# A change to a kernel

A Trainium2 kernel in raw Bass for eight cores. Each change is traced through the code before it is run; then its result is given, and at the end why.

## The inputs

From the reference program:

~~~python
D_MODEL = 1024
BATCH = 8
SEQ = 4096
DEPTH = 2
DEC_BATCH = 4
DEC_SEQ = 4096
PAST_LEN = 128
CHUNK = 128
A_HEADS = 4
A_HEAD_DIM = 128
A_WIDTH = A_HEADS * A_HEAD_DIM
B_WINDOWS = (2, 4, 8, 16)
B_GROUPS = len(B_WINDOWS)
B_GROUP_DIM = 128
B_WIDTH = B_GROUPS * B_GROUP_DIM
AB_IN = 2 * A_WIDTH + B_WIDTH
AB_OUT = A_WIDTH + B_WIDTH
C_WIDTH = D_MODEL
CONV_W = 3
D_FF = -(-8 * D_MODEL // (3 * 256)) * 256
N_AB_LAYERS = (DEPTH + 1) // 2
N_C_LAYERS = DEPTH // 2
EPS = 1e-6
kernel_name = "hybrid_gmlp_pool_shortconv_encoder"
def setup_inputs(seed: int = 0) -> dict:
    key = jax.random.key(seed)
    ks = jax.random.split(key, 17)
    f32 = jnp.float32
    nrm = lambda k, shape, scale: jax.random.normal(k, shape, f32) * scale
    return {
        "x_prompt": jax.random.normal(ks[0], (BATCH, SEQ, D_MODEL), f32),
        "x_sample": jax.random.normal(ks[1], (DEC_BATCH, DEC_SEQ, D_MODEL), f32),
        "norm_g": 1.0 + nrm(ks[2], (DEPTH, 4, D_MODEL), 0.02),
        "ab_w_in": nrm(ks[3], (N_AB_LAYERS, D_MODEL, AB_IN), D_MODEL ** -0.5),
        "ab_v_norm_g": 1.0 + nrm(ks[4], (N_AB_LAYERS, A_WIDTH), 0.02),
        "ab_w_spatial": nrm(ks[5], (N_AB_LAYERS, A_HEADS, CHUNK, CHUNK), CHUNK ** -0.5),
        "ab_b_spatial": 1.0 + nrm(ks[6], (N_AB_LAYERS, A_HEADS, CHUNK), 0.02),
        "ab_w_pool": nrm(ks[7], (N_AB_LAYERS, B_GROUPS, B_GROUP_DIM, B_GROUP_DIM), B_GROUP_DIM ** -0.5),
        "ab_pool_scale": 1.0 + nrm(ks[8], (N_AB_LAYERS, B_WIDTH), 0.02),
        "ab_w_out": nrm(ks[9], (N_AB_LAYERS, AB_OUT, D_MODEL), AB_OUT ** -0.5),
        "c_w_in": nrm(ks[10], (N_C_LAYERS, D_MODEL, 3 * C_WIDTH), D_MODEL ** -0.5),
        "c_conv_w": nrm(ks[11], (N_C_LAYERS, CONV_W, C_WIDTH), CONV_W ** -0.5),
        "c_w_out": nrm(ks[12], (N_C_LAYERS, C_WIDTH, D_MODEL), C_WIDTH ** -0.5),
        "ffn_w_gate": nrm(ks[13], (DEPTH, D_MODEL, D_FF), D_MODEL ** -0.5),
        "ffn_w_up": nrm(ks[14], (DEPTH, D_MODEL, D_FF), D_MODEL ** -0.5),
        "ffn_w_down": nrm(ks[15], (DEPTH, D_FF, D_MODEL), D_FF ** -0.5),
    }
~~~

## The kernel

This version passes the check below. Parts that the changes do not touch are left out, as marked.

~~~python
import contextlib
import numpy as np
import concourse.bass as bass
import concourse.mybir as mybir
from concourse.bass_utils import run_bass_kernel_spmd
F32 = mybir.dt.float32
BF16 = mybir.dt.bfloat16
AF = mybir.ActivationFunctionType
ALU = mybir.AluOpType
D = 1024
SEQ = 4096
DFF = 2816
NFF = 22
EPS = 1e-6
N_CORES = 8
FULL_TILES = [512] * 8
PART_TILES = [384, 512, 384, 384, 384]
TILE_T = FULL_TILES + PART_TILES
NT = len(TILE_T)
HALO_TILE = 8
SEG_FIRST = (0, 8)
SEG_LAST = (7, 12)
def tile_width(t):
    return TILE_T[t] + (160 if t == HALO_TILE else 16)
ZC0, UC0, VC0, O0, FF0, DN0, CC0, O1, FF1, DN1 = 0, 2, 4, 6, 10, 32, 40, 48, 52, 74
NSLAB = 82
SLAB_COLS = [2048] * 10 + [2048] * 22 + [2816] * 8 + [3072] * 8 + [2048] * 4 + [2048] * 22 + [2816] * 8
SLAB_OFF = [0]
# ... lines 29 to 34 stand in the diff
    k = w.shape[0]
    sub = w[:, cols].reshape(k // 128, 128, len(cols))
    return np.ascontiguousarray(sub.transpose(1, 0, 2)).reshape(128, -1)
# ... lines 38 to 41 left out
    for lo in (1024, 1280):
        parts.append(_pack_k(w_in, ar(lo, lo + 256)))
    for lo in (0, 256):
# ... lines 45 to 70 left out
C_CW = 68
# ... lines 72 to 113 left out
class Sig:
    def __init__(self, step=1):
        self.sem, self.step, self.count, self.value = None, step, 0, {}
    def tick(self, *key):
        self.count += self.step
        self.value[key] = self.count
        return self.step
    def at(self, *key):
        return self.value.get(key, 1)
    def has(self, *key):
        return key in self.value
class Count:
    def then_inc(self, sem, by):
        return self
    def wait_ge(self, sem, value):
        return self
# ... lines 130 to 133 left out
def advance(steps, k):
    for _ in range(k):
        if next(steps, "end") == "end":
            return
def finish_steps(steps):
    for _ in steps:
        pass
SIG_NAMES = ("group", "evac", "rstd", "square", "vn", "tap0", "fold", "xg", "sqsum", "scaled", "resid", "pooled",
             "stats", "shift", "mixed", "gated", "ffh", "cvprod", "conv1", "conv2", "convd", "edge", "cast", "setup",
# ... lines 143 to 149 stand in the diff
N1_SUMS = {(0, 0): 11, (0, 1): 13, (1, 0): 16, (1, 1): 18}
N1_PAIRS = [8, 9, 10, 11, 13, 14, 15, 16]
CHAIN_AT, PRE_SUMS, PRE_ROOT, XN_AT, XG_AT = 8, (15, 19), 19, 19, 21
# ... lines 153 to 178 left out
def build_nc():
    nc = bass.Bass("TRN2", target_bir_lowering=False)
    xin = [nc.dram_tensor(f"xin{t}", [128, 8 * tile_width(t)], F32, kind="ExternalInput").ap() for t in range(NT)]
# ... lines 182 to 185 left out
    ice_d = nc.dram_tensor("ice", [128, NT * 64], F32, kind="ExternalInput").ap()
    wbf = nc.dram_tensor("wbf", [SLAB_OFF[-1]], BF16).ap()
    width = lambda t: TILE_T[t] + int(t == HALO_TILE)
    x1d = [nc.dram_tensor(f"x1d{t}", [128, 8, width(t)], F32).ap() for t in range(NT)]
    x3d = [nc.dram_tensor(f"x3d{t}", [128, 8, TILE_T[t]], F32).ap() for t in range(NT)]
    g3d = [nc.dram_tensor(f"g3d{t}", [128, 8, TILE_T[t]], BF16).ap() for t in range(NT)]
    h0d = [nc.dram_tensor(f"h0d{t}", [128, NFF, width(t)], BF16).ap() for t in range(NT)]
    es = contextlib.ExitStack()
    def sb(name, shape, dt):
        return es.enter_context(nc.sbuf_tensor(name, shape, dt))
    with es:
        XW = 544
        XA = [sb(f"XA{s}", [128, 8, XW], F32) for s in range(2)]
        X2 = sb("X2", [128, 8, 512], F32)
        X = [XA[0], XA[1], X2]
# ... lines 201 to 212 stand in the diff
        TT = [sb(f"TT{r}", [128, 512], F32) for r in range(2)]
        CST = sb("CST", [128, NCST], F32)
        WSPB = sb("WSPB", [128, NWSP], BF16)
        ICE = [sb(f"ICE{i}", [128, 64], F32) for i in range(2)]
        ONES = sb("ONES", [128, 128], BF16)
        RS1 = sb("RS1", [128, XW], F32)
# ... lines 219 to 221 left out
        SQP = sb("SQP", [128, 8, 512], BF16)
# ... lines 223 to 227 left out
        EC = [sb(f"EC{s}", [128, 8, 6], F32) for s in range(2)]
        PL = [sb(f"PL{s}", [128, 8], F32) for s in range(2)]
        TMP = sb("TMP", [128, 5, 8], F32)
# ... lines 231 to 235 left out
        (group, evac, rstd, square, vn, tap0, fold, xg_ready, sqsum, scaled, resid, pooled, stats, shift, mixed, gated,
         ffh, cvprod, conv1, conv2, convd, edge, cast, setup, pedge, ends, pconst, ppart, pleft,
         halocol) = (S[name] for name in SIG_NAMES)
        dma_sem = lambda name: es.enter_context(nc.semaphore(name))
        cst_in, wsp_in = dma_sem("cst_in"), dma_sem("wsp_in")
        ice_in = [dma_sem(f"ice{i}") for i in range(2)]
        x_in = [[dma_sem(f"xi{a}{c}") for c in range(8)] for a in range(2)]
# ... lines 243 to 251 stand in the diff
        ring_in = [dma_sem(f"rg{i}") for i in range(NRS)]
        stage_in = [dma_sem(f"st{i}") for i in range(4)]
        wb_out = [dma_sem(f"wb{i}") for i in range(4)]
        cast_dma = [dma_sem(f"cv{g}") for g in range(len(CAST_GROUPS))]
        Hc = [ARENA[:, k * 256:(k + 1) * 256].bitcast(BF16) for k in range(NFF)]
        Zt = ARENA[:, 0:2304].rearrange("p (g w) -> p g w", g=4)
# ... lines 258 to 265 left out
        HPART = (0, 6, 12, 17, NFF)
# ... lines 267 to 271 left out
        CW = lambda k, c: CST[:, C_CW + k * 8 + c: C_CW + k * 8 + c + 1]
        CW8 = lambda k: CST[:, C_CW + k * 8: C_CW + k * 8 + 8]
        BSR = lambda h, n: CST[:, C_BS + 128 * h:C_BS + 128 * h + 128].unsqueeze(1).broadcast_to([128, n, 128])
        MASK = [CST[:, C_MASK + k:C_MASK + k + 1] for k in range(2)]
        nchunk = lambda t: TILE_T[t] // 128 + int(t == HALO_TILE)
        zparts = lambda t: [(0, TILE_T[t] + (32 if t == HALO_TILE else 16))] if TILE_T[t] < 500 else [(0, 264), (264, 528)]
# ... lines 278 to 297 stand in the diff
        n_first = [k for k in range(len(USES)) if first[k]]
        store_no = {USES[k][0]: i for i, k in enumerate(n_first)}
        stage_of, stage_uses = {}, [0] * 4
        rot = 0
        for k in n_first:
            cols = SLAB_COLS[USES[k][0]]
# ... lines 304 to 310 left out
        last_staged = (n_first[-1], 1)
# ... lines 312 to 327 left out
        def tensor_program(pe):
# ... lines 329 to 361 left out
            def post_sum(k, t, q):
                sums(SQ, q, oute(k, t), POST, post_freed[0], ("post", k, t))
                if q == 1:
                    post_freed[0] = ("post", k, t)
# ... lines 366 to 369 left out
            def zvu(n):
# ... lines 371 to 383 left out
                T = TILE_T[n]
# ... lines 385 to 422 left out
                                pe.wait_ge(xg_ready.sem, xg_ready.at("pre", 1, c, kc))
# ... lines 424 to 427 left out
            def mix(n):
                T = TILE_T[n]
# ... lines 430 to 442 left out
            def out_group(k, t, i, s3, col, nk, rhs):
                b = bank(("o", k, t, i), evac, "id", k, t, i)
                Te = oute(k, t)
                for kc in range(nk):
                    if i == 0:
                        if k == 0:
                            if kc < 4:
                                pe.wait_ge(pooled.sem, pooled.at(t, kc))
                                if pedge.has(t, kc):
                                    pe.wait_ge(pedge.sem, pedge.at(t, kc))
                            else:
                                pe.wait_ge(gated.sem, gated.at(t, kc - 4))
# ... lines 455 to 463 stand in the diff
                        else:
                            pe.wait_ge(ffh.sem, ffh.at(1, t, kc))
                    ins = pe.matmul(PS[:, b, 0:Te], s3[:, kc, col:col + 128], rhs(kc), start=kc == 0, stop=kc == nk - 1)
                ins.then_inc(group.sem, group.tick("o", k, t, i))
            def out(k, t):
                Te = oute(k, t)
                for i in range(8):
                    if k in (0, 2):
                        if i % 2 == 0:
                            s3 = slab_ready((O0 if k == 0 else O1) + i // 2, t).rearrange("p (k c) -> p k c", k=8)
                        if k == 0:
                            out_group(k, t, i, s3, i % 2 * 128, 8,
                                      lambda kc: Rt[:, kc, 0:Te] if kc < 4 else AB[kc - 4][:, 0:Te])
                        else:
                            out_group(k, t, i, s3, i % 2 * 128, 8, lambda kc: CB[t % 2][:, kc, 0:Te])
# ... lines 479 to 485 stand in the diff
                Te = width(t) if l == 0 else TILE_T[t]
                xg = XG[1 + t % 2] if l == 0 else XG[2 - 2 * (t % 2)]
                for f in range(NFF):
# ... lines 489 to 497 stand in the diff
                                            start=kc == 0, stop=kc == 7)
                        ins.then_inc(group.sem, group.tick("gp"[u], l, t, f))
# ... lines 500 to 513 left out
            def fold_pool():
                for s in range(4):
                    k = use_of[O0 + s, 0]
                    s3 = place[k].rearrange("p (k c) -> p k c", k=8)
                    pe.wait_ge(cast.sem, cast.at(k, 1))
# ... lines 519 to 561 left out
            for i, _ in enumerate(out(2, LAST)):
                if i == 0:
                    post_sum(2, LAST - 1, 1)
                if i == 7:
                    pre_sum(2, LAST - 1, 0)
                    pre_sum(2, LAST - 1, 1)
# ... lines 568 to 573 stand in the diff
                finish_steps(out(3, n))
            post_sum(3, LAST, 1)
        def scalar_program(act):
# ... lines 577 to 584 left out
            def root(out, src, n, key):
                act.activation(out=out, in_=src, func=AF.Ln, scale=1.0, bias=EPS).then_inc(rstd.sem, rstd.tick("ln", *key))
                act.wait_ge(rstd.sem, rstd.at("ln", *key))
                act.activation(out=out, in_=out, func=AF.Exp, scale=-0.5, bias=0.0).then_inc(rstd.sem, rstd.tick(*key))
            def n1(t):
                HW = tile_width(t) // 2
                for h in range(2):
                    sl = slice(h * HW, h * HW + HW)
                    for c in range(8):
                        if h == 0:
                            act.wait_ge(x_in[t % 2][c], 16 * (t // 2 + 1))
                        s = sq_slot(SQ, c, ("n1", t, h))
                        act.activation(out=s[:, 0:HW], in_=XA[t % 2][:, c, sl], func=AF.Square, scale=1.0, bias=0.0).then_inc(
# ... lines 598 to 604 left out
            def zvu(n):
                T = TILE_T[n]
# ... lines 607 to 614 left out
                for j in range(4):
# ... lines 616 to 619 left out
                    last = n != HALO_TILE and j % 2 == 1
# ... lines 621 to 672 left out
                        act.wait_ge(ends.sem, ends.at("ec", c, k - 2))
                    elif c > 0:
                        act.wait_ge(ends.sem, ends.at("ec", c - 1, 7))
# ... lines 676 to 717 left out
                        square.sem, square.tick("pre", k, t, c))
# ... lines 719 to 723 left out
                    act.wait_ge(xg_ready.sem, xg_ready.at("pre", *r2_last[0], 7))
# ... lines 725 to 739 left out
                            act.wait_ge(ends.sem, ends.at("ec", LAST, 7))
# ... lines 741 to 785 left out
            def conv_and_out(n):
                key = (1, n) if n < NT else (2, LAST - 2)
                ci = cin(n - 1, range(8))
# ... lines 789 to 841 left out
        def vector_program(dve):
# ... lines 843 to 854 left out
            def xn_out(t):
                W = tile_width(t)
# ... lines 857 to 870 left out
            def pool(n):
                T = TILE_T[n]
# ... lines 873 to 892 left out
                for g in range(4):
                    src = Pt if g % 2 == 0 else Qt
# ... lines 895 to 926 left out
            def mix(n):
                T = TILE_T[n]
                nj = T // 128
                for h in range(4):
# ... lines 931 to 940 left out
                    if n == HALO_TILE:
                        dve.scalar_tensor_tensor(out=fb[:, T:T + 1], in0=PS[:, b, T:T + 1], scalar=gv,
                                                 in1=CST[:, C_BSH + h:C_BSH + h + 1], op0=ALU.mult, op1=ALU.add).then_inc(
# ... lines 944 to 946 left out
                    if h == 0:
                        dve.wait_ge(pooled.sem, pooled.at(n, 3))
                        if pedge.has(n, 3):
                            dve.wait_ge(pedge.sem, pedge.at(n, 3))
                    dve.tensor_tensor(out=AB[h][:, 0:Te], in0=fb[:, 0:Te], in1=H[:, h, 0:Te], op=ALU.mult).then_inc(
                        gated.sem, gated.tick(n, h))
                    yield
            def scale(k, t, c):
# ... lines 955 to 958 left out
                dve.tensor_tensor(out=H[:, c, 0:Te], in0=H[:, c, 0:Te], in1=R1[:, 0:Te], op=ALU.mult).then_inc(
                    scaled.sem, scaled.tick(k, t, c))
            def add(k, t, c):
                Te = oute(k, t)
                dve.wait_ge(scaled.sem, scaled.at(k, t, c))
                if k == 0 and t == HALO_TILE and c == 0:
                    dve.tensor_copy(out=XA[t % 2][:, :, 8 + Te - 1:8 + Te], in_=XA[t % 2][:, :, Te + 23:Te + 24]).then_inc(
                        halocol.sem, halocol.tick(t))
# ... lines 967 to 974 stand in the diff
                pre = quads(SQP, ("pre", k, t), oute(k, t)) if k < 3 else iter(())
                for c in range(9):
# ... lines 977 to 986 left out
            def xg_out(k, t):
                Te = oute(k, t)
                xg = XG[1 + t % 2] if k == 0 else XG[0] if k == 1 else XG[1]
                for c in range(8):
                    if c == 0:
                        dve.wait_ge(rstd.sem, rstd.at("pre", k, t))
                        if k == 0 and t >= 2:
                            dve.wait_ge(group.sem, group.at("p", 0, t - 2, NFF - 1))
                        elif k == 1:
                            dve.wait_ge(group.sem, group.at("c", t - 1, 7, 0) if t else group.at("vlast", LAST))
                        elif k == 2 and t == 0:
                            dve.wait_ge(group.sem, group.at("p", 0, LAST, NFF - 1))
# ... lines 999 to 1002 left out
                                                 xg_ready.sem, xg_ready.tick("pre", k, t, c))
# ... lines 1004 to 1023 left out
            def cin(c, chunks):
                T, Te = TILE_T[c], width(c)
                last = chunks[-1]
                for k in [*chunks, last + 1]:
                    if k <= last:
# ... lines 1029 to 1033 left out
                            dve.wait_ge(ends.sem, ends.at("ec", c, k - 2))
                        elif c > 0:
                            dve.wait_ge(ends.sem, ends.at("ec", c - 1, 7))
                        dve.tensor_tensor(out=TT[r][:, 0:Te], in0=PS[:, bank_of.get(("c", c, k, 2), 2), 0:Te],
                                          in1=GC[:, 0:Te], op=ALU.mult).then_inc(cvprod.sem, cvprod.tick(c, k))
                        yield
                    if k > chunks[0]:
# ... lines 1041 to 1043 left out
                        dve.scalar_tensor_tensor(out=CV[r][:, 1:T - 1], in0=TT[r][:, 1:T - 1], scalar=CW(1, d),
                                                 in1=CV[r][:, 1:T - 1], op0=ALU.mult, op1=ALU.add).then_inc(
# ... lines 1046 to 1048 left out
                        dve.scalar_tensor_tensor(out=CV[r][:, 1:T - 1], in0=TT[r][:, 2:T], scalar=CW(2, d),
                                                 in1=CV[r][:, 1:T - 1], op0=ALU.mult, op1=ALU.add).then_inc(
# ... lines 1051 to 1054 left out
                        if d == 0:
                            if c >= 2:
                                dve.wait_ge(group.sem, group.at("o", 2, c - 2, 7))
                            elif c == 0:
                                dve.wait_ge(group.sem, group.at("o", 0, LAST, 7))
                            else:
                                for h in range(4):
                                    dve.wait_ge(h_out[h], 16 * h_stores(h, LAST))
# ... lines 1063 to 1081 stand in the diff
                    k = n_first[cast_done[0]]
                    if before[k] is not None:
                        dve.wait_ge(group.sem, group.at(*USES[before[k]][1]))
                        if first[before[k]]:
                            m = store_no[USES[before[k]][0]]
                            dve.wait_ge(wb_out[m % 4], 16 * (m // 4 + 1))
                    npc = stage_of[k, 0][3]
                    for i in range(npc):
                        h, m, w, _ = stage_of[k, i]
                        dve.wait_ge(stage_in[h], 16 * m)
                        dve.tensor_copy(out=place[k][:, i * w:i * w + w], in_=STG[h][:, 0:w]).then_inc(
                            cast.sem, cast.tick(k, i))
# ... lines 1094 to 1100 left out
            for n in range(NT + 1):
                fs = ffn(0, n - 1) if n > 0 else iter(range(NFF))
                if n < NT:
# ... lines 1104 to 1113 left out
                    pre, xg = quads(SQP, ("pre", 0, n), width(n)), xg_out(0, n)
# ... lines 1115 to 1117 left out
                for f, _ in enumerate(fs, OUT_AT):
# ... lines 1119 to 1127 left out
                    if f in (XN_AT, XN_AT + 1):
                        advance(xn, 4)
                    if n < NT and f == XG_AT:
                        finish_steps(xg)
            def conv_and_out(n):
                key = (1, n) if n < NT else (2, LAST - 2)
# ... lines 1134 to 1147 stand in the diff
                finish_steps(xg_out(*key))
            for n in range(NT):
                post = quads(SQ, ("post", 1, n), width(n))
# ... lines 1151 to 1176 left out
        def pool_program(pool):
            cast_next = [NDIRECT]
            def cast_dram(last):
                while cast_next[0] < last:
                    j = cast_next[0]
                    g = [i for i, (lo, hi) in enumerate(CAST_GROUPS) if lo <= j < hi][0]
                    lo, hi = SLAB_OFF[j], SLAB_OFF[j + 1]
                    pool.dma_start(out=wbf[lo:hi].rearrange("(p c) -> p c", p=128),
                                   in_=wsrc[lo:hi].rearrange("(p c) -> p c", p=128)).then_inc(cast_dma[g], 16)
                    cast_next[0] += 1
            def pool_edges(n):
                T = TILE_T[n]
                ic = ICE[n % 2]
                first_one = True
                for g in range(4):
                    src = Pt if g % 2 == 0 else Qt
                    for ed in range(2):
                        if n not in (SEG_FIRST if ed == 0 else SEG_LAST):
                            continue
                        if first_one:
                            pool.wait_ge(ice_in[n % 2], 16 * (n // 2 + 1))
# ... lines 1198 to 1201 left out
                        pool.tensor_tensor(out=EDG[:, k * 8:k * 8 + 8], in0=src[:, g, 8 + c0:16 + c0],
                                           in1=ic[:, g * 16 + ed * 8:g * 16 + ed * 8 + 8], op=ALU.mult).then_inc(
                                               ppart.sem, ppart.tick("edg", n, k))
                        pool.wait_ge(ppart.sem, ppart.at("edg", n, k))
                        pool.tensor_tensor(out=Rt[:, g, c0:c0 + 8], in0=EDG[:, k * 8:k * 8 + 8],
                                           in1=Zt[:, g, 8 + c0:16 + c0], op=ALU.subtract).then_inc(
                                               pedge.sem, pedge.tick(n, g))
            def end_columns(c, chunks):
                T = TILE_T[c]
                s = c % 2
                for k in chunks:
# ... lines 1213 to 1219 stand in the diff
                    if c == HALO_TILE:
                        pool.tensor_copy(out=HAL[:, k:k + 1], in_=TT[r][:, T:T + 1])
                    pool.wait_ge(evac.sem, evac.at("cB", c, k))
                    pool.tensor_copy(out=EC[s][:, k, 4:6], in_=GB[r][:, 0:T:T - 1]).then_inc(
                        ends.sem, ends.tick("ec", c, k))
            def edges(t):
                T = TILE_T[t]
                s = t % 2
                e = lambda k: EC[s][:, :, k]
                tm = lambda k: TMP[:, k, :]
                pool.wait_ge(ends.sem, ends.at("ec", t, 7))
                pool.tensor_tensor(out=tm(1), in0=e(0), in1=CW8(1), op=ALU.mult).then_inc(ppart.sem, ppart.tick(1, t))
                pool.tensor_tensor(out=tm(2), in0=e(1), in1=CW8(2), op=ALU.mult).then_inc(ppart.sem, ppart.tick(2, t))
                pool.wait_ge(ppart.sem, ppart.at(2, t))
                pool.tensor_tensor(out=tm(1), in0=tm(1), in1=tm(2), op=ALU.add).then_inc(ppart.sem, ppart.tick(3, t))
                pool.wait_ge(ppart.sem, ppart.at(3, t))
                if t not in SEG_FIRST or t == HALO_TILE:
                    if t == HALO_TILE:
                        pool.tensor_scalar(out=tm(3), in0=HAL[:, :], scalar1=MASK[0], scalar2=None, op0=ALU.mult).then_inc(
                            ppart.sem, ppart.tick(4, t))
                        pool.wait_ge(ppart.sem, ppart.at(4, t))
                        pool.tensor_tensor(out=tm(3), in0=tm(3), in1=CW8(0), op=ALU.mult).then_inc(
                            ppart.sem, ppart.tick(5, t))
                    else:
                        pool.tensor_tensor(out=tm(3), in0=EC[1 - s][:, :, 3], in1=CW8(0), op=ALU.mult).then_inc(
# ... lines 1245 to 1276 left out
                        ends.sem, ends.tick("last", t))
                else:
                    pool.tensor_copy(out=tm(4), in_=tm(1)).then_inc(ends.sem, ends.tick("last", t))
            pool.memset(ONES[:, :], 1.0 / D).then_inc(pconst.sem, pconst.tick("ones"))
            pool.wait_ge(cst_in, 16)
            def store_h(t, p):
                q = 11 * t + p
                pool.wait_ge(ffh.sem, ffh.at(0, t, 2 * p + 1))
                pool.dma_start(out=h0d[t][:, 2 * p:2 * p + 2, :], in_=HS[:, 2 * q % 8:2 * q % 8 + 2, 0:width(t)]).then_inc(
                    h_out[q % 4], 16)
            def store_x(k, t, h):
                pool.wait_ge(resid.sem, resid.at(k, t, 4 * h + 3))
                c = slice(4 * h, 4 * h + 4)
                if k == 0:
                    pool.dma_start(out=x1d[t][:, c, :], in_=XA[t % 2][:, c, 8:8 + width(t)]).then_inc(x1_out[t % 2][h], 16)
                elif k == 2:
                    pool.dma_start(out=x3d[t][:, c, :], in_=X[t % 3][:, c, 0:TILE_T[t]]).then_inc(x3_out[t % 3][h], 16)
                else:
                    pool.dma_start(out=yout[t].rearrange("p (c w) -> p c w", c=8)[:, c, :],
                                   in_=X[1 + t % 2][:, c, 0:TILE_T[t]]).then_inc(y_out[t % 2][h], 16)
            def store_g3(t, h):
                pool.wait_ge(xg_ready.sem, xg_ready.at("pre", 2, t, 4 * h + 3))
                c = slice(4 * h, 4 * h + 4)
                pool.dma_start(out=g3d[t][:, c, :], in_=XG[1][:, c, 0:TILE_T[t]]).then_inc(g3_out[h], 16)
            for n in range(NT + 1):
                if n < NT:
                    pool_edges(n)
# ... lines 1304 to 1311 stand in the diff
                if n < NT and n >= 3:
                    for h in range(2):
                        store_x(2, n - 3, h)
                    for h in range(2):
                        store_g3(n - 3, h)
# ... lines 1317 to 1322 stand in the diff
                    for h in range(2):
                        store_g3(n - 3, h)
# ... lines 1325 to 1331 left out
        load_no, loads_on = {}, [0] * NRS
        for k in range(len(USES)):
            if not first[k]:
                loads_on[k % NRS] += 1
# ... lines 1336 to 1394 stand in the diff
                    h, _, w, _ = stage_of[k, i]
                    if stage_prev[k, i] is not None:
                        sp.wait_ge(cast.sem, cast.at(*stage_prev[k, i]))
                    sp.dma_start(out=STG[h][:, 0:w], in_=flat(wsrc, j)[:, i * w:i * w + w]).then_inc(stage_in[h], 16)
            def store_slab(k):
                j = USES[k][0]
                m = store_no[j]
                if O0 <= j < FF0:
                    sp.wait_ge(fold.sem, fold.at(k, 1))
                sp.wait_ge(cast.sem, cast.at(k, stage_of[k, 0][3] - 1))
                if m >= 4:
                    sp.wait_ge(wb_out[m % 4], 16 * (m // 4))
# ... lines 1407 to 1412 stand in the diff
                        m = store_no[USES[before[k]][0]]
                        sp.wait_ge(wb_out[m % 4], 16 * (m // 4 + 1))
                if j < NDIRECT:
                    m = store_no[j]
                    sp.wait_ge(wb_out[m % 4], 16 * (m // 4 + 1))
                else:
                    g = [i for i, (lo, hi) in enumerate(CAST_GROUPS) if lo <= j < hi][0]
# ... lines 1420 to 1426 stand in the diff
                if first[k]:
                    stage(k)
                    waiting.append(k)
                    if len(waiting) > 2:
                        store_slab(waiting.pop(0))
                else:
                    while waiting:
                        store_slab(waiting.pop(0))
# ... lines 1435 to 1459 stand in the diff
        programs = (tensor_program, scalar_program, vector_program, pool_program, sync_program)
        for _ in range(2):
# ... lines 1462 to 1473 left out
def prepare_core_inputs(core, xall, inp, wsrc):
# ... lines 1475 to 1477 left out
    for t in range(NT):
        sq, off, T = tiles[t]
        W = tile_width(t)
# ... lines 1481 to 1491 left out
        for g in range(4):
            h = 2 ** g
            for ed in range(2):
                pos = off + (np.arange(8) if ed == 0 else T - 8 + np.arange(8))
# ... lines 1496 to 1515 left out
~~~

## The check

Each version is built for the chip and then run in the instruction-level simulator with its race detector on. The run must end, and the outputs must be finite and agree with the reference within bounds. A version can fail by a data race, a semaphore race, a deadlock, NaN or inf, wrong values, a read of memory that it has not written, or a refusal by the build. The simulator fills memory that was never written with NaN and refuses most reads of bytes that still belong to an earlier tile.

## Change 1, to the kernel above

~~~diff
--- before.py
+++ after.py
@@ -29,6 +29,7 @@
 for _u in SLAB_COLS:
     SLAB_OFF.append(SLAB_OFF[-1] + 128 * _u)
 CAST_GROUPS = [(32, 36), (36, 40), (40, 44), (44, 48), (48, 52), (52, 58), (58, 66), (66, 74), (74, 82)]
+CAST_A = 52
 NDIRECT = 32
 STAGE_COLS = 1024
 def _pack_k(w, cols):
@@ -143,7 +144,7 @@
              "pedge", "ends", "pconst", "ppart", "pleft", "halocol")
 OUT_GPOST = (1, 3, 5, 7)
 OUT_GPRE = (2, 4, 6, None)
-NRS = 12
+NRS = 16
 LAST = NT - 1
 MIX_AT, OUT_AT = 5, 7
 N1_SLOT = [8, 8, 9, 9, 10, 10, 11, 11, 13, 13, 13, 14, 14, 15, 15, 16, 16, 18]
@@ -201,12 +202,12 @@
         XG = [sb(f"XG{s}", [128, 8, XW], BF16) for s in range(3)]
         H = sb("H", [128, 8, 512], F32)
         ARENA = sb("ARENA", [128, 27 * 256], F32)
-        CB = [sb(f"CB{s}", [128, 8, 512], BF16) for s in range(2)]
+        CBB = sb("CB", [128, 16, 512], BF16)
+        CB = [CBB[:, 8 * s:8 * s + 8, :] for s in range(2)]
         Rt = CB[0][:, 0:4, :]
         VN = CB[0][:, 4:8, :]
         HS = CB[1]
-        NRP = 46
-        RING = sb("RG", [128, NRP * 256], BF16)
+        RING = sb("RG", [128, 46 * 256], BF16)
         GC = sb("GC0", [128, 512], F32)
         GB = [sb(f"GB{r}", [128, 512], F32) for r in range(2)]
         CV = [sb(f"CV{r}", [128, 512], F32) for r in range(2)]
@@ -243,9 +244,9 @@
         x1_out = [[dma_sem(f"xo{a}{h}") for h in range(2)] for a in range(2)]
         x1_in = [[dma_sem(f"x1{a}{h}") for h in range(2)] for a in range(3)]
         x3_out = [[dma_sem(f"x3o{a}{h}") for h in range(2)] for a in range(3)]
-        x3_in = [dma_sem(f"x3i{a}") for a in range(2)]
+        x3_in = [[dma_sem(f"x3i{a}{h}") for h in range(2)] for a in range(2)]
         g3_out = [dma_sem(f"g3o{h}") for h in range(2)]
-        g3_in = [dma_sem(f"g3i{a}") for a in range(2)]
+        g3_in = [[dma_sem(f"g3i{a}{h}") for h in range(2)] for a in range(2)]
         h_out = [dma_sem(f"ho{a}") for a in range(4)]
         h_in = [dma_sem(f"hi{a}") for a in range(4)]
         y_out = [[dma_sem(f"y{a}{h}") for h in range(2)] for a in range(2)]
@@ -278,20 +279,36 @@
         zlast = lambda t: len(zparts(t)) - 1
         oute = lambda k, t: width(t) if k < 2 else TILE_T[t]
         USES = ring_plan()
-        place, before, first = [], [], []
-        pos, owner, seen = 0, {}, set()
-        for k, (j, _) in enumerate(USES):
+        flat_x = lambda x, n: x[:, :, :].rearrange("p a b -> p (a b)").bitcast(BF16)[:, 0:256 * n]
+        AREA = {"RG": (RING[:, :], 46), "X2": (flat_x(X2, 32), 32), "XA0": (flat_x(XA[0], 34), 34),
+                "CB": (CBB[:, :, :].rearrange("p a b -> p (a b)"), 32),
+                "XG2": (XG[2][:, :, :].rearrange("p a b -> p (a b)"), 17)}
+        def areas(j, t):
+            if j < DN0:
+                return ("RG", "X2") if (t >= 2 if j < FF0 else t >= 1) else ("RG",)
+            if j < FF1:
+                return ("RG", "XG2") if t < LAST else ("RG",)
+            return ("RG", "CB", "XA0") if t >= 1 else ("RG", "CB")
+        place, before, first, lies_in = [], [], [], []
+        area, pos, owner, seen = "RG", 0, {}, set()
+        for k, (j, key) in enumerate(USES):
             n = SLAB_COLS[j] // 256
-            if pos + n > NRP:
-                pos = 0
-            olds = [owner[p] for p in range(pos, pos + n) if p in owner]
+            allowed = areas(j, key[2] if key[0] in "opg" else key[1])
+            if area not in allowed:
+                area, pos = "RG", 0
+            while pos + n > AREA[area][1]:
+                area, pos = allowed[(allowed.index(area) + 1) % len(allowed)], 0
+            pages = [(area, p) for p in range(pos, pos + n)]
+            olds = [owner[p] for p in pages if p in owner]
             before.append(max(olds) if olds else None)
-            for p in range(pos, pos + n):
+            for p in pages:
                 owner[p] = k
-            place.append(RING[:, pos * 256:pos * 256 + SLAB_COLS[j]])
+            place.append(AREA[area][0][:, pos * 256:(pos + n) * 256])
+            lies_in.append(area)
             first.append(j < NDIRECT and j not in seen)
             seen.add(j)
             pos += n
+        last_in = {a: max(k for k in range(len(USES)) if lies_in[k] == a) for a in AREA}
         use_of = {}
         for k, (j, key) in enumerate(USES):
             use_of[j, key[2] if key[0] in "opg" else key[1]] = k
@@ -455,9 +472,9 @@
                         elif k == 2:
                             if kc == 0:
                                 pe.wait_ge(ends.sem, ends.at("last", t))
-                                if edge.has(t):
-                                    pe.wait_ge(edge.sem, edge.at(t))
                             pe.wait_ge(convd.sem, convd.at(t, kc))
+                            if edge.has(t, kc):
+                                pe.wait_ge(edge.sem, edge.at(t, kc))
                         elif k == 1:
                             if kc in HPART:
                                 pe.wait_ge(h_in[HPART.index(kc)], 16 * (t + 1))
@@ -479,7 +496,7 @@
                     else:
                         s3 = slab_ready((DN0 if k == 1 else DN1) + i, t).rearrange("p (k c) -> p k c", k=NFF)
                         out_group(k, t, i, s3, 0, NFF, lambda kc: Hc[kc][:, 0:Te])
-                    if i == 5:
+                    if i == 5 and (k, t) != (2, LAST):
                         post_sum(k, t, 0)
                     yield
             def ffn(l, t):
@@ -489,9 +506,9 @@
                     s3 = slab_ready((FF0 if l == 0 else FF1) + f, t).rearrange("p (k c) -> p k c", k=8)
                     for u in range(2):
                         b = bank(("gp"[u], l, t, f), *((ffh, l, t, f) if u else (evac, "silu", l, t, f)))
-                        if l == 1 and f == 0 and u == 0:
-                            pe.wait_ge(g3_in[t % 2], 16 * (t // 2 + 1))
                         for kc in range(8):
+                            if l == 1 and f == 0 and u == 0 and kc % 4 == 0:
+                                pe.wait_ge(g3_in[t % 2][kc // 4], 16 * (t // 2 + 1))
                             if l == 0 and f == 0 and u == 0:
                                 pe.wait_ge(xg_ready.sem, xg_ready.at("pre", 0, t, kc))
                             ins = pe.matmul(PS[:, b, 0:Te], s3[:, kc, u * 128:u * 128 + 128], xg[:, kc, 0:Te],
@@ -568,6 +585,8 @@
             for n in range(NT):
                 for f, _ in enumerate(ffn(1, n)):
                     if f == 0:
+                        if n == 0:
+                            post_sum(2, LAST, 0)
                         post_sum(*((3, n - 1) if n else (2, LAST)), 1)
                     if n == 0 and f in (6, 10):
                         pre_sum(2, LAST, (f - 6) // 4)
@@ -967,8 +986,8 @@
                     dve.wait_ge(halocol.sem, halocol.at(t))
                 if k == 1 and c % 4 == 0:
                     dve.wait_ge(x1_in[t % 3][c // 4], 16 * (t // 3 + 1))
-                if k == 3 and c == 0:
-                    dve.wait_ge(x3_in[t % 2], 16 * (t // 2 + 1))
+                if k == 3 and c % 4 == 0:
+                    dve.wait_ge(x3_in[t % 2][c // 4], 16 * (t // 2 + 1))
                 dve.tensor_tensor(out=x_now(k, t, c), in0=x_now(k, t, c), in1=H[:, c, 0:Te], op=ALU.add).then_inc(
                     resid.sem, resid.tick(k, t, c))
             def chain(k, t):
@@ -1063,19 +1082,18 @@
                         dve.tensor_tensor(out=CB[c % 2][:, d, 1:T - 1], in0=GB[r][:, 1:T - 1], in1=CV[r][:, 1:T - 1],
                                           op=ALU.mult).then_inc(convd.sem, convd.tick(c, d))
                         yield
-            def edge_before(t):
-                s, sp_ = t % 2, 1 - t % 2
+            def edge_before(t, k):
+                last = 1 - t % 2
                 Tp = TILE_T[t - 1]
-                tm = TMP[:, 0, :]
-                dve.wait_ge(ends.sem, ends.at("ec", t, 7))
-                dve.tensor_tensor(out=tm, in0=EC[s][:, :, 0], in1=CW8(2), op=ALU.mult).then_inc(
-                    edge.sem, edge.tick("a", t))
-                dve.wait_ge(edge.sem, edge.at("a", t))
-                dve.wait_ge(ends.sem, ends.at("last", t - 1))
-                dve.tensor_tensor(out=tm, in0=tm, in1=PL[sp_][:, :], op=ALU.add).then_inc(edge.sem, edge.tick("b", t))
-                dve.wait_ge(edge.sem, edge.at("b", t))
-                dve.tensor_tensor(out=CB[sp_][:, :, Tp - 1], in0=tm, in1=EC[sp_][:, :, 5], op=ALU.mult).then_inc(
-                    edge.sem, edge.tick(t - 1))
+                if k == 0:
+                    dve.wait_ge(ends.sem, ends.at("last", t - 1))
+                dve.wait_ge(cvprod.sem, cvprod.at(t, k))
+                dve.scalar_tensor_tensor(out=TMP[:, 0, k:k + 1], in0=TT[k % 2][:, 0:1], scalar=CW(2, k),
+                                         in1=PL[last][:, k:k + 1], op0=ALU.mult, op1=ALU.add).then_inc(
+                                             edge.sem, edge.tick("sum", t, k))
+                dve.wait_ge(edge.sem, edge.at("sum", t, k))
+                dve.tensor_tensor(out=CB[last][:, k, Tp - 1:Tp], in0=TMP[:, 0, k:k + 1], in1=EC[last][:, k, 5:6],
+                                  op=ALU.mult).then_inc(edge.sem, edge.tick(t - 1, k))
             cast_done = [0]
             def cast_to(slab):
                 while cast_done[0] < len(n_first) and USES[n_first[cast_done[0]]][0] < min(slab, NDIRECT):
@@ -1134,14 +1152,16 @@
                 ci = cin(n - 1, range(8))
                 pre = quads(SQP, ("pre", *key), oute(*key))
                 for k in range(8):
-                    advance(ci, 4 if k else 1)
+                    advance(ci, 1)
+                    if n - 1 not in SEG_FIRST:
+                        edge_before(n - 1, k)
+                    if k > 0:
+                        advance(ci, 3)
                     scale(*key, k)
                     add(*key, k)
                     if k in (2, 4, 6):
                         advance(pre, 1)
                 finish_steps(ci)
-                if n - 1 not in SEG_FIRST:
-                    edge_before(n - 1)
                 finish_steps(pre)
                 if n >= 2:
                     finish_steps(quads(SQ, ("post", 2, n - 2), TILE_T[n - 2]))
@@ -1213,7 +1233,7 @@
                     r = k % 2
                     pool.wait_ge(cvprod.sem, cvprod.at(c, k))
                     if k == 0 and c >= 2:
-                        pool.wait_ge(edge.sem, edge.at(c - 2) if edge.has(c - 2) else 1)
+                        pool.wait_ge(edge.sem, edge.at(c - 2, 7) if edge.has(c - 2, 7) else 1)
                         pool.wait_ge(ppart.sem, ppart.at("done", c - 1))
                     pool.tensor_copy(out=EC[s][:, k, 0:2], in_=TT[r][:, 0:2])
                     pool.tensor_copy(out=EC[s][:, k, 2:4], in_=TT[r][:, T - 2:T])
@@ -1304,8 +1324,8 @@
                 for p in range(11):
                     if n > 0:
                         store_h(n - 1, p)
-                    if n >= 2 and p % 2 == 1:
-                        cast_dram(min(NDIRECT + 5 * (n - 2) + p // 2 + 1, NSLAB))
+                    if n >= 2 and p in (2, 7):
+                        cast_dram(min(NDIRECT + 2 * (n - 2) + p // 5 + 1, CAST_A))
                     if n < NT and p in (6, 8):
                         store_x(0, n, (p - 6) // 2)
             for n in range(NT + 2):
@@ -1317,6 +1337,8 @@
                 if 1 <= n <= NT:
                     end_columns(n - 1, range(8))
                     edges(n - 1)
+                    if n >= 2:
+                        cast_dram(min(CAST_A + 3 * (n - 1), NSLAB))
                 if n >= NT:
                     for h in range(2):
                         store_x(2, n - 3, h)
@@ -1336,59 +1358,59 @@
                 load_no[k] = loads_on[k % NRS]
         flat = lambda t, j: t[SLAB_OFF[j]:SLAB_OFF[j + 1]].rearrange("(p c) -> p c", p=128)
         def sync_program(sp):
-            def load_x(t):
+            def load_x(t, c):
                 W = tile_width(t)
-                src = xin[t].rearrange("p (c w) -> p c w", c=8)
-                for c in range(8):
-                    if t >= 2 and c % 4 == 0:
-                        sp.wait_ge(x1_out[t % 2][c // 4], 16 * (t // 2))
-                        if c == 0:
-                            sp.wait_ge(xg_ready.sem, xg_ready.at("pre", 0, t - 2, 7))
-                    sp.dma_start(out=XA[t % 2][:, c, 0:W], in_=src[:, c, :]).then_inc(x_in[t % 2][c], 16)
-                if t >= 2 and t - 2 in SEG_FIRST + SEG_LAST:
-                    sp.wait_ge(pedge.sem, pedge.at(t - 2, 3))
-                sp.dma_start(out=ICE[t % 2][:, :], in_=ice_d[:, t * 64:t * 64 + 64]).then_inc(ice_in[t % 2], 16)
-            def load_x1(t):
-                for h in range(2):
-                    c = slice(4 * h, 4 * h + 4)
-                    sp.wait_ge(x1_out[t % 2][h], 16 * (t // 2 + 1))
-                    if t >= 3:
-                        sp.wait_ge(x3_out[t % 3][h], 16 * (t // 3))
-                        sp.wait_ge(xg_ready.sem, xg_ready.at("pre", 2, t - 3, 4 * h + 3))
-                    elif t == 2:
-                        sp.wait_ge(cast.sem, cast.at(*last_staged))
-                    else:
-                        u = LAST - t
-                        sp.wait_ge(x1_out[t][h], 16 * (u // 2 + 1))
-                        sp.wait_ge(xg_ready.sem, xg_ready.at("pre", 0, u, 7))
-                    sp.dma_start(out=X[t % 3][:, c, 0:width(t)], in_=x1d[t][:, c, :]).then_inc(x1_in[t % 3][h], 16)
-            def load_h(t):
+                if t >= 2:
+                    sp.wait_ge(x1_out[t % 2][c // 4], 16 * (t // 2))
+                    if c == 0:
+                        sp.wait_ge(xg_ready.sem, xg_ready.at("pre", 0, t - 2, 7))
+                sp.dma_start(out=XA[t % 2][:, c, 0:W], in_=xin[t].rearrange("p (c w) -> p c w", c=8)[:, c, :]).then_inc(
+                    x_in[t % 2][c], 16)
+                if c == 7:
+                    if t >= 2 and t - 2 in SEG_FIRST + SEG_LAST:
+                        sp.wait_ge(pedge.sem, pedge.at(t - 2, 3))
+                    sp.dma_start(out=ICE[t % 2][:, :], in_=ice_d[:, t * 64:t * 64 + 64]).then_inc(ice_in[t % 2], 16)
+            def load_x1(t, h):
+                c = slice(4 * h, 4 * h + 4)
+                sp.wait_ge(x1_out[t % 2][h], 16 * (t // 2 + 1))
+                if t >= 3:
+                    sp.wait_ge(x3_out[t % 3][h], 16 * (t // 3))
+                    sp.wait_ge(xg_ready.sem, xg_ready.at("pre", 2, t - 3, 4 * h + 3))
+                elif t == 2:
+                    sp.wait_ge(group.sem, group.at(*USES[last_in["X2"]][1]))
+                else:
+                    u = LAST - t
+                    sp.wait_ge(x1_out[t][h], 16 * (u // 2 + 1))
+                    sp.wait_ge(xg_ready.sem, xg_ready.at("pre", 0, u, 7))
+                sp.dma_start(out=X[t % 3][:, c, 0:width(t)], in_=x1d[t][:, c, :]).then_inc(x1_in[t % 3][h], 16)
+            def load_h(t, q):
                 sp.wait_ge(group.sem, group.at("o", 1, t - 1, 7) if t else group.at("o", 0, LAST, 7))
                 for h in range(4):
                     sp.wait_ge(h_out[h], 16 * h_stores(h, t))
-                for q in range(4):
-                    lo, hi = HPART[q], HPART[q + 1]
-                    sp.dma_start(out=ARENA[:, lo * 256:hi * 256].bitcast(BF16).rearrange("p (f w) -> p f w", w=512)[
-                        :, :, 0:width(t)], in_=h0d[t][:, lo:hi, :]).then_inc(h_in[q], 16)
-            def load_g3(t):
+                lo, hi = HPART[q], HPART[q + 1]
+                sp.dma_start(out=ARENA[:, lo * 256:hi * 256].bitcast(BF16).rearrange("p (f w) -> p f w", w=512)[
+                    :, :, 0:width(t)], in_=h0d[t][:, lo:hi, :]).then_inc(h_in[q], 16)
+            def load_g3(t, h):
+                c = slice(4 * h, 4 * h + 4)
                 if t >= 2:
                     sp.wait_ge(group.sem, group.at("p", 1, t - 2, NFF - 1))
+                elif t == 1:
+                    sp.wait_ge(group.sem, group.at("c", LAST, 7, 0))
                 else:
-                    sp.wait_ge(group.sem, group.at("c", LAST, 7, 0) if t else group.at("p", 0, LAST - 1, NFF - 1))
-                for h in range(2):
-                    sp.wait_ge(g3_out[h], 16 * (t + 1))
-                sp.dma_start(out=XG[2 - 2 * (t % 2)][:, :, 0:TILE_T[t]], in_=g3d[t][:, :, :]).then_inc(g3_in[t % 2], 16)
-            def load_x3(t):
+                    sp.wait_ge(group.sem, group.at(*USES[last_in["XG2"]][1]))
+                sp.wait_ge(g3_out[h], 16 * (t + 1))
+                sp.dma_start(out=XG[2 - 2 * (t % 2)][:, c, 0:TILE_T[t]], in_=g3d[t][:, c, :]).then_inc(
+                    g3_in[t % 2][h], 16)
+            def load_x3(t, h):
+                c = slice(4 * h, 4 * h + 4)
                 u = LAST - 2 + t
-                for h in range(2):
-                    sp.wait_ge(x3_out[t % 3][h], 16 * (t // 3 + 1))
-                    if t >= 2:
-                        sp.wait_ge(y_out[t % 2][h], 16 * (t // 2))
-                    else:
-                        sp.wait_ge(x3_out[u % 3][h], 16 * (u // 3 + 1))
-                if t < 2:
+                sp.wait_ge(x3_out[t % 3][h], 16 * (t // 3 + 1))
+                if t >= 2:
+                    sp.wait_ge(y_out[t % 2][h], 16 * (t // 2))
+                else:
+                    sp.wait_ge(x3_out[u % 3][h], 16 * (u // 3 + 1))
                     sp.wait_ge(xg_ready.sem, xg_ready.at("pre", 2, u, 7))
-                sp.dma_start(out=X[1 + t % 2][:, :, 0:TILE_T[t]], in_=x3d[t][:, :, :]).then_inc(x3_in[t % 2], 16)
+                sp.dma_start(out=X[1 + t % 2][:, c, 0:TILE_T[t]], in_=x3d[t][:, c, :]).then_inc(x3_in[t % 2][h], 16)
             def stage(k):
                 j = USES[k][0]
                 for i in range(stage_of[k, 0][3]):
@@ -1407,6 +1429,16 @@
                 sp.dma_start(out=flat(wbf, j), in_=place[k]).then_inc(wb_out[m % 4], 16)
             def load(k):
                 j = USES[k][0]
+                if lies_in[k] == "X2":
+                    sp.wait_ge(cast.sem, cast.at(*last_staged))
+                elif lies_in[k] == "XG2":
+                    sp.wait_ge(group.sem, group.at("p", 0, LAST - 1, NFF - 1))
+                elif lies_in[k] == "CB":
+                    sp.wait_ge(group.sem, group.at("o", 2, LAST, 7))
+                elif lies_in[k] == "XA0":
+                    sp.wait_ge(xg_ready.sem, xg_ready.at("pre", 2, LAST, 7))
+                    for h in range(2):
+                        sp.wait_ge(x3_out[LAST % 3][h], 16 * (LAST // 3 + 1))
                 if before[k] is not None:
                     sp.wait_ge(group.sem, group.at(*USES[before[k]][1]))
                     if first[before[k]]:
@@ -1420,7 +1452,8 @@
                     sp.wait_ge(cast_dma[g], 16 * (CAST_GROUPS[g][1] - CAST_GROUPS[g][0]))
                 sp.dma_start(out=place[k], in_=flat(wbf, j)).then_inc(ring_in[k % NRS], 16)
             sp.dma_start(out=CST[:, :], in_=cst_d[:, :]).then_inc(cst_in, 16)
-            load_x(0)
+            for c in range(8):
+                load_x(0, c)
             sp.dma_start(out=WSPF[:, 0:NWSP], in_=wsp_d[:, :]).then_inc(wsp_in, 16)
             waiting = []
             for k in range(len(USES)):
@@ -1435,25 +1468,30 @@
                     load(k)
                 j, key = USES[k]
                 t = key[2] if key[0] in "opg" else key[1]
-                if j == O0 + 3 and t < LAST:
-                    load_x(t + 1)
-                if j == FF0 + 14 and t == LAST:
-                    load_x1(1)
-                    load_x1(2)
-                    load_h(0)
-                    load_x1(0)
-                if j == DN0 + 3 and t == 1:
-                    load_h(1)
-                if j == CC0 + 1 and t + 1 >= 3 and t < LAST:
-                    load_x1(t + 1)
-                if j == CC0 + 2 and t == LAST:
-                    load_g3(0)
-                if j == CC0 + 3 and t + 2 < NT:
-                    load_h(t + 2)
-                if j == FF1 + 12:
-                    load_x3(t)
-                    if t < LAST:
-                        load_g3(t + 1)
+                if FF0 + 3 <= j < FF0 + 7 and t + 2 < NT:
+                    load_x(t + 2, j - FF0 - 3)
+                if O0 <= j < O0 + 4 and t < LAST:
+                    if t == 0:
+                        load_x(1, j - O0)
+                    load_x(t + 1, j - O0 + 4)
+                if t == LAST and FF0 + 9 <= j < FF0 + 13:
+                    load_h(0, j - FF0 - 9)
+                if t == LAST and j in (FF0 + 14, FF0 + 16):
+                    load_x1(0, (j - FF0 - 14) // 2)
+                if t == 0 and DN0 <= j < CC0 and j % 2 == 1:
+                    load_x1(1 + (j - DN0) // 4, (j - DN0) // 2 % 2)
+                if t == 1 and DN0 + 3 <= j < DN0 + 7:
+                    load_h(1, j - DN0 - 3)
+                if j in (CC0 + 1, CC0 + 2) and 2 <= t < LAST:
+                    load_x1(t + 1, j - CC0 - 1)
+                if CC0 + 4 <= j < O1 and t + 2 < NT:
+                    load_h(t + 2, j - CC0 - 4)
+                if t == LAST and j in (CC0 + 5, CC0 + 6):
+                    load_g3(0, j - CC0 - 5)
+                if j in (FF1 + 8, FF1 + 12):
+                    load_x3(t, (j - FF1 - 8) // 4)
+                if j in (FF1 + 10, FF1 + 14) and t < LAST:
+                    load_g3(t + 1, (j - FF1 - 10) // 4)
             for a in range(2):
                 for h in range(2):
                     sp.wait_ge(y_out[a][h], 16 * ((NT + 1 - a) // 2))
~~~

### Trace

1. The hunks in order.
- Constants: `CAST_A = 52`, `NRS` 12→16 (one `ring_in` semaphore per slab index modulo 16).
- Buffers: `CBB` joins both `CB` halves; `RING` keeps 46 pages of 256 bf16 columns.
- Semaphores: `x3_in` and `g3_in` become one per half.
- Slab placement: areas RG (46 pages), X2 (32), XA0 (34), CB (32), XG2 (17), chosen by `areas(j, t)`; `lies_in`, `last_in` are new.
- Tensor: `edge` waited per chunk; `post_sum(2, LAST, 0)` moved into the first FFN-1 trip; `g3_in` waited at kc 0 and 4.
- Vector: `x3_in` per half; `edge_before(t, k)` per chunk, placed inside `conv_and_out`.
- Pool: `edge.at(c - 2, 7)`; the DRAM weight casts are rescheduled.
- Sync: `load_x`, `load_x1`, `load_h`, `load_g3`, `load_x3` are cut into pieces and issued after particular slab loads; `load(k)` has entry waits for each new area.

2. X2 as slab space. X2 has 8*512 fp32 = 8192 bf16 columns = 32 pages, matching `flat_x(X2, 32)`. Does a slab land on staging data? `load` waits `cast.at(*last_staged)`, the wait formerly guarding `load_x1(2)`. FF0 uses X2 only for t >= 1 and first uses are t = 0, so no staged slab is itself placed in X2. The later `load_x1(2, h)` waits for the group of `last_in["X2"]`. That pair of waits covers entry and exit.

3. XG2. 8*544 = 4352 columns = 17 pages. Entry waits `group.at("p", 0, LAST - 1, NFF - 1)`; `xg = XG[1 + t % 2]` for l = 0 shows odd t reading XG2, and LAST-1 = 11 is odd. `load_g3(0, h)` waits for the last XG2 slab's group. Order holds.

4. Semaphore reuse with `NRS = 16`: could load k and k+16 be in flight together? Slabs of 8 pages fit 5 in RG and 4 in X2, nine, or for FF1 5 in RG, 4 in CB and 4 in XA0, thirteen; 11-page slabs fit 4 in RG, 2 in CB, 3 in XA0, nine. Each load waits for the group that used its pages, so sixteen in flight in one phase is out of reach.

5. `edge_before(t, k)`. It reads `TT[k % 2][:, 0:1]` after `cvprod.at(t, k)` and `PL[last]` after `ends.at("last", t - 1)`, and waits on `edge` "sum" before the product. The semaphore between the two Vector instructions is needed, since the Trainium skill's Vector engine page says program order alone does not make a read after write safe there; it is present. EC[last] columns are kept until tile t+1, whose Pool copy waits `edge.at(c - 2, 7)`. The PE waits `edge.at(t, kc)`. These lines close.

6. Placement of the down slabs. `SLAB_COLS` gives DN0..DN0+7 2816 columns, so n = 11. For DN0 <= j < FF1 and t < LAST, `areas` returns ("RG", "XG2").
- RG takes pages 0, 11, 22, 33; the next would need 44+11 = 55 > 46, so it moves to XG2.
- XG2 takes 0..11; 11+11 = 22 > 17, so it returns to RG at 0.
- The cycle is therefore five slabs. If the phase starts partway through RG, the first wrap still brings it to this cycle within the t = 0 slabs.

7. What does that make of `load_h(1, q)`? The new lines are `if t == 1 and DN0 + 3 <= j < DN0 + 7: load_h(1, j - DN0 - 3)`, run after `load(k)` of the same slab. So part 0 follows the load of DN0+3, part 1 DN0+4, part 2 DN0+5, part 3 DN0+6, all for t = 1.

8. Number the slabs: t = 0 has 0..7, t = 1 has 8..15. The PE order lines of this phase are left out. The old `load_h(t + 2)` after CC0+3 of tile t waits `group.at("o", 1, t + 1, 7)`, so the DN0 slabs of t+1 must come before that point, consistent with out(1,0), out(1,1), then conv of tile 0. Slabs inserted among 8..15 would only bring page reuse nearer.
- Slab 11 (DN0+3): before = 6, which is group ("o",1,0,6). Then `load_h(1, 0)` waits ("o",1,0,7). Both can come.
- Slab 12 (DN0+4): before = 7, ("o",1,0,7). Then part 1 is issued.
- Slab 13 (DN0+5): before = 8, so `sp.wait_ge(group.sem, group.at(*USES[before[k]][1]))` waits for ("o",1,1,0).

9. Can ("o",1,1,0) finish? In `out_group`, i = 0 and k = 1 run `if kc in HPART: pe.wait_ge(h_in[HPART.index(kc)], 16 * (t + 1))`, with HPART = (0, 6, 12, 17, 22). At t = 1 the PE needs 32 on all four `h_in`. Parts 0 and 1 reach 32. At kc = 12 `h_in[2]` stands at 16, from tile 0. Its next increment belongs to `load_h(1, 2)`, behind slab 13's load on the same Sync queue. `ins.then_inc(group.sem, ...)` comes only after kc = 21.

So Sync waits for the PE's group and the PE waits for Sync's DMA. Could another queue issue that part? `h_in` is incremented only in `load_h`, in `sync_program`. The before version issued all four parts after DN0+3, where four-slab reuse pointed at 7, still tile 0. The split moves parts 2 and 3 past the point where the space holds tile 1's own first slab.

10. Remaining places. `load_h(t + 2, q)` at CC0+4..7 waits on out(1, t+1), ahead of conv t in the inferred order; the parts serve a later tile, so no similar cycle shows. `load_h(0, q)` in FF0 of LAST precedes all DN0 loads. `load_g3(0, h)` and `load_x3` per half have matching counts: 16*(t // 2 + 1) on each half.

11. Weighing: the placement and edge changes hold on the printed lines. The wait cycle at slab DN0+5 of tile 1 depends on no timing: Sync's load needs `group("o",1,1,0)`, and that group needs `load_h(1, 2)` behind the load. The forecast is that phase 1 stops at its second tile and the check ends with a deadlock.

Verdict before the run: it deadlocks (chance of passing: 5 in 100).

### Result

The version deadlocked.

~~~text
DeadlockException: Deadlock detected!
simulate(): machine quiescent with 5 timeline(s) still parked — deadlock:
  Core 0: PE waits for SP, SP waits for PE.
  Core 0: PE is stuck at I-9410 (EventSemaphore, just before kernel.py:483): hi2 (Sem182) is 16 and must be >= 32. SP I-43686 (DMACopy, kernel.py:1391) would add 16, but comes 8 instructions after I-43678, where SP is stuck; 11 more instructions would add to it.
  Core 0: SP is stuck at I-43678 (EventSemaphore, just before kernel.py:1453): s_group (Sem100) is 1042 and must be >= 1043. PE I-9421 (Matmult, kernel.py:483) would add 1, but comes 11 instructions after I-9410, where PE is stuck; 1316 more instructions would add to it.
  Core 0: ACT is stuck at I-27426 (EventSemaphore, just before kernel.py:605): s_group (Sem100) is 1042 and must be >= 1044. PE I-9421 (Matmult, kernel.py:483) would add 1, but comes 11 instructions after I-9410, where PE is stuck; 1316 more instructions would add to it.
  Core 0: PL is stuck at I-40832 (EventSemaphore, just before kernel.py:1238): s_cvprod (Sem117) is 0 and must be >= 1. DVE I-35376 (TensorTensor, kernel.py:1056) would add 1, but comes 79 instructions after I-35297, where DVE is stuck; 103 more instructions would add to it.
  Core 0: DVE is stuck at I-35297 (EventSemaphore, just before kernel.py:978): s_rstd (Sem102) is 134 and must be >= 136. ACT I-27428 (Activation, kernel.py:605) would add 1, but comes 2 instructions after I-27426, where ACT is stuck; 129 more instructions would add to it.
~~~

## Trying a fix

Step 9 found it: `hi2` at 16, not 32, is part 2 of tile 1; `s_group` at 1042, not 1043, is ("o",1,1,0). Parts must precede DN0+5. Likewise, `load_g3(0, h)` likely awaits an `XG2` slab, O1 of tile 11, queued later; `areas` must bar it.

~~~diff
--- before.py
+++ after.py
@@ -288,5 +288,5 @@
                 return ("RG", "X2") if (t >= 2 if j < FF0 else t >= 1) else ("RG",)
             if j < FF1:
-                return ("RG", "XG2") if t < LAST else ("RG",)
+                return ("RG", "XG2") if t < (LAST if j < O1 else LAST - 1) else ("RG",)
             return ("RG", "CB", "XA0") if t >= 1 else ("RG", "CB")
         place, before, first, lies_in = [], [], [], []
@@ -1481,6 +1481,6 @@
                 if t == 0 and DN0 <= j < CC0 and j % 2 == 1:
                     load_x1(1 + (j - DN0) // 4, (j - DN0) // 2 % 2)
-                if t == 1 and DN0 + 3 <= j < DN0 + 7:
-                    load_h(1, j - DN0 - 3)
+                if t == 1 and DN0 + 1 <= j < DN0 + 5:
+                    load_h(1, j - DN0 - 1)
                 if j in (CC0 + 1, CC0 + 2) and 2 <= t < LAST:
                     load_x1(t + 1, j - CC0 - 1)
~~~

All four parts now follow loads that wait at most for tile 0's groups, and their own wait is ("o",1,0,7), which needs no later slab. Barring O1 of tile LAST - 1 from `XG2` keeps its last slab before CC0+5 of LAST, so `load_g3(0, h)` can proceed. Page placement shifts only from the O1 slabs of tile LAST - 1 on. Later phases, with slabs in `CB` and `XA0`, were never reached and rest partly on left-out lines; a hidden race there is the main risk. Chance of passing: 77 in 100.

The patched version passed the check.

The pass confirms that both hunks together end the deadlock. The `load_h(1, q)` hunk cures the cycle by order and keeps one part per slab load; its four parts now follow DN0+1 to DN0+4, so Sync meets ("o", 1, 0, 7) two slab loads earlier. The `areas` hunk gives up `XG2` for the O1 slabs of tile LAST - 1. It rests on the left-out `ring_plan` and was not tested alone; the patched version was not run on a chip.

## Why change 1 failed

The rule comes from the code: Sync runs its program in order, and only `load_h` adds to `h_in`, so no part may stand behind a slab load that waits for a group which needs that part. Before the change, all four parts followed the load of DN0+3, whose pages came free with tile 0.

The second hunk rests on the same rule: a wait for the last slab in `XG2` must not stand ahead of that slab's load on Sync. Before the change, `load_g3(0)` waited only for ("p", 0, LAST - 1, NFF - 1) and the stores. No run showed this second cycle.

The waits are real semaphore waits, so a chip would hang too (not run). The Trainium skill's page on debugging hangs lists unsatisfiable waits as a cause.

The trace in hindsight. The forecast was right. Step 9 decided it, on the reuse distance of five from step 6 and the placement in step 7. Step 3 likely missed a second fault when it said of XG2 that the order holds. By the order that `conv_and_out` suggests, the O1 slabs of tile LAST - 1 are loaded after the CC0 slabs of LAST, and the change lets them lie in XG2. If one does, `load_g3(0, h)`, issued at CC0+5 and CC0+6 of LAST, would wait for the group of a slab whose load stands behind it on Sync. The `areas` hunk of the patched version removes that. Step 11 repeated the same likely error when it said that the placement changes hold. With `ring_plan` left out this is inferred, and the failing run stopped before it. Steps 8 and 10 rested on `ring_plan` too, for the order of slab uses. The failing run bears out the order of the down slabs of tiles 0 and 1, and the patched version ran through the later loads of step 10 without a deadlock.

To carry over. When loads are spread between ring-slab loads on one in-order queue, number the slabs and find each one's page predecessor. If that predecessor's use needs a load issued further down the same queue, the two wait on each other for ever.
